# A change to a kernel

A Trainium2 kernel in raw Bass. Each change is traced through the code before it is run; then its result is given, and at the end why.

## The inputs

From the reference program:

~~~python
D_MODEL = 1024
BATCH = 1
SEQ = 1024
DEPTH = 1
DEC_BATCH = 1
DEC_SEQ = 32
PAST_LEN = 128
CHUNK = 64
Q_BLOCK = 128
RET_HEADS = 4
RET_DK = 128
RET_DV = 256
DA_HEADS = 4
DA_DK = 128
DA_DV = 256
D_FF = 2816
CONV_W = 3
PLE_DIM = 256
ROPE_THETA = 10000.0
EPS = 1e-6
RET_QK = RET_HEADS * RET_DK
RET_V = RET_HEADS * RET_DV
DA_QK = DA_HEADS * 2 * DA_DK
DA_V = DA_HEADS * DA_DV
IN_WIDTHS = (RET_QK, RET_QK, RET_V, RET_V, DA_QK, DA_QK, DA_V, D_MODEL, D_MODEL)
D_IN = sum(IN_WIDTHS)
SPLIT_IDX = [int(v) for v in np.cumsum(IN_WIDTHS)[:-1]]
kernel_name = 'hybrid_retention_diffattn_stream_step'
_drawn_inputs = setup_inputs
def setup_inputs(seed: int = 0) -> dict:
    key = jax.random.key(seed)
    ks = iter(jax.random.split(key, 32))
    def nrm(shape, scale):
        return jax.random.normal(next(ks), shape, jnp.float32) * scale
    def gain(shape):
        return 1.0 + nrm(shape, 0.02)
    return {
        'x_prompt': nrm((BATCH, SEQ, D_MODEL), 1.0),
        'x_sample': nrm((DEC_BATCH, DEC_SEQ, D_MODEL), 1.0),
        'cache_k': nrm((DEPTH, DEC_BATCH, PAST_LEN, DA_HEADS, 2, DA_DK), 1.0),
        'cache_v': nrm((DEPTH, DEC_BATCH, PAST_LEN, DA_HEADS, DA_DV), 1.0),
        'state_ret': nrm((DEPTH, DEC_BATCH, RET_HEADS, RET_DK, RET_DV), 0.3),
        'state_conv': nrm((DEPTH, DEC_BATCH, CONV_W - 1, 2 * D_FF), 1.0),
        'p_prompt': nrm((DEPTH, BATCH, SEQ, PLE_DIM), 1.0),
        'p_sample': nrm((DEPTH, DEC_BATCH, DEC_SEQ, PLE_DIM), 1.0),
        'g_mix': gain((DEPTH, D_MODEL)),
        'w_in': nrm((DEPTH, D_MODEL, D_IN), D_MODEL ** -0.5),
        'g_qn': gain((DEPTH, DA_DK)),
        'g_kn': gain((DEPTH, DA_DK)),
        'lam_q1': nrm((DEPTH, DA_DK), 0.1),
        'lam_k1': nrm((DEPTH, DA_DK), 0.1),
        'lam_q2': nrm((DEPTH, DA_DK), 0.1),
        'lam_k2': nrm((DEPTH, DA_DK), 0.1),
        'g_dnorm': gain((DEPTH, DA_DV)),
        'w_ret_br': nrm((DEPTH, RET_V, D_MODEL), RET_V ** -0.5),
        'w_da_br': nrm((DEPTH, DA_V, D_MODEL), DA_V ** -0.5),
        'w_out': nrm((DEPTH, D_MODEL, D_MODEL), D_MODEL ** -0.5),
        'g_ffn': gain((DEPTH, D_MODEL)),
        'w_up': nrm((DEPTH, D_MODEL, 2 * D_FF), D_MODEL ** -0.5),
        'conv_w': nrm((DEPTH, CONV_W, 2 * D_FF), CONV_W ** -0.5),
        'conv_b': nrm((DEPTH, 2 * D_FF), 0.02),
        'w_down': nrm((DEPTH, D_FF, D_MODEL), D_FF ** -0.5),
        'g_ple': gain((DEPTH, D_MODEL)),
        'w_ple_gate': nrm((DEPTH, D_MODEL, D_MODEL), D_MODEL ** -0.5),
        'w_ple': nrm((DEPTH, PLE_DIM, D_MODEL), PLE_DIM ** -0.5),
    }
def setup_inputs(seed=0):
    import zlib
    import numpy as np
    out = dict(_drawn_inputs(seed))
    spreads = {}
    factors = {'g_qn': 6.474, 'g_dnorm': 6.877, 'g_ffn': 2.92, 'conv_b': 4.584, 'g_ple': 8.0}
    for name, (base, spread) in spreads.items():
        noise = np.random.default_rng([zlib.crc32(name.encode()), seed]).standard_normal(out[name].shape)
        drawn = base * np.exp(spread * noise) if base else spread * noise
        out[name] = __import__('jax').numpy.asarray(drawn.astype(out[name].dtype))
    for name, factor in factors.items():
        out[name] = (out[name] * factor).astype(out[name].dtype)
    return out
~~~

## The kernel

This version passes the check below. Parts that the changes do not touch are left out, as marked.

~~~python
import math
from contextlib import ExitStack
import concourse.bass as bass
from concourse import mybir
F32 = mybir.dt.float32
F32R = mybir.dt.float32r
ALU = mybir.AluOpType
ACT = mybir.ActivationFunctionType
AX_X = mybir.AxisListType.X
P = 128
D = 1024
KT = D // P
NP = 1024
NS = 32
NT = NP + NS
PAST = 128
TILES = NP // P + 1
LAST = TILES - 1
THIRD = NT // 3
HEADS = 4
DK, DV = 128, 256
# ... lines 22 to 24 left out
UW = NT + 2 * GAP
# ... lines 26 to 31 left out
C_RQ, C_RK, C_RV, C_RG, C_DQ, C_DK, C_DV, C_GA = 0, 512, 1024, 2048, 3072, 4096, 5120, 6144
GATES = 24
FIRST = 12
# ... lines 35 to 45 left out
EARLY = 2
RET_GATE_SLOT, DIFF_GATE_SLOT = 3, 6
L_B1 = TILES
# ... lines 49 to 58 stand in the diff
    return P if i < LAST else NS
def kernel_program(nc, t):
    with ExitStack() as ctx:
# ... lines 62 to 70 left out
        a_hi = sb("a_hi", [P, KT * NT], F32R)
        a_lo_at = -(-nc.sbuf_base // 32) * 32
        a_lo = sb("a_lo", [P, KT * NT], F32R)
        a_pre = nc.alloc_sbuf_tensor_at("a_pre", [P, KT * NT], F32, offset=a_lo_at)
        full = sb("full", [P, KT * NT])
        scr = sb("scr", [P, 6 * UW])
# ... lines 77 to 84 left out
        ps = ctx.enter_context(nc.psum_tensor("ps", [P, 8, 512], F32))
        gates_d = dram("gates_d", [GATES, P, NT])
        o_d = dram("o_d", [16, P, NT])
        xt_d = dram("xt_d", [KT, P, NT])
        hid_d = dram("hid_d", [FT, P, NT])
        def ahi(k):
            return a_hi[:, k * NT:(k + 1) * NT]
        def alo(k):
            return a_lo[:, k * NT:(k + 1) * NT]
        def apre(k):
            return a_pre[:, k * NT:(k + 1) * NT]
        def x(k):
            return full[:, k * NT:(k + 1) * NT]
        def row(j, n=NT):
            return scr[:, j * UW:j * UW + n]
# ... lines 100 to 106 left out
        xin = scr[:, 0:3 * D].rearrange("p (b n) -> p b n", b=3)
        vecs = scr[:, 3 * D:3 * D + 4 * P].rearrange("p (b n) -> p b n", b=4)
        xn = scr[:, 3 * D + 4 * P:5 * D + 4 * P].rearrange("p (b n) -> p b n", b=2)
        a_pre_k = a_pre[:, :].rearrange("p (k n) -> p k n", k=KT)
        a_lo_k = a_lo[:, :].rearrange("p (k n) -> p k n", k=KT)
        a_hi_k = a_hi[:, :].rearrange("p (k n) -> p k n", k=KT)
        class Carve:
            def __init__(self, tensor, words):
                self.tensor, self.words, self.at = tensor, words, 0
            def take(self, n):
                self.at += n
                assert self.at <= self.words
                return self.tensor[:, self.at - n:self.at]
        f, s = Carve(full, KT * NT), Carve(scr, 6 * UW)
        cos = f.take(8 * 64).rearrange("p (t c) -> p t c", t=8)
        sin = f.take(8 * 64).rearrange("p (t c) -> p t c", t=8)
        gqk = f.take(2 * P).rearrange("p (g c) -> p g c", g=2)
        mask = f.take(2 * P)
# ... lines 125 to 130 stand in the diff
        rope_b = s.take(512)
        qk = s.take(2 * 512).rearrange("p (b n) -> p b n", b=2)
        e0 = s.take(1024)
        e1 = s.take(1024)
        a_w = s.take(1024)
        q_t = s.take(2 * 2 * P).rearrange("p (b m n) -> p b m n", b=2, m=2)
# ... lines 137 to 143 stand in the diff
        q_d = k_t[:, 1, 512:768].rearrange("p (b n) -> p b n", b=2)
        gate_row = scr[:, 512 + 2 * 512 + 1024:512 + 2 * 512 + 1024 + NT]
        s_p, s_s = e0[:, 0:DV], e0[:, DV:2 * DV]
        names = """const_in gain_in vec_in xt_st gain_tr gain_ev vec_tr vec_ev lam_m lam_s lam_e lam_d
            x_tr x_ev_a x_ev_d xs_done xr_done xi_done xn_done xn_tr tail_x gate_part gate_ev gate_sig a_used hid_used sq_done ssq_done ssq_bc rms_rt rms_inv g_scaled
            w_begun tail_begun pre_done hi_done lo_done w_hi_done down_hi w_split acc_done acc_free
            head_const head_in ret_proj rope_m rope_done kd_done v_done qk_tr qk_ev qd_done
            sc_done sm_done o_done kv_done state_done o_sq o_rt o_inv o_nrm ot_tr ot_ev s_out
# ... lines 152 to 157 left out
        S = {n: sem(n) for n in names.split()}
# ... lines 159 to 161 left out
        side_in = [sem(f"side_in{j}") for j in range(3)]
        hid_in = [sem(f"hid_in{j}") for j in range(len(HID_GROUPS) - 1)]
        gate_st = [sem(f"gate_st{j}") for j in range(2)]
        ot_st = [sem(f"ot_st{j}") for j in range(2)]
# ... lines 166 to 181 left out
        def side(q):
            return row(3 + q % 3) if q >= 4 else full[:, k_t_at + q * NT:k_t_at + (q + 1) * NT]
# ... lines 184 to 209 left out
        def _(sp):
# ... lines 211 to 223 left out
            for at, n, name in ((0, 8, "g_mix"), (8, 8, "g_ffn"), (16, 8, "g_ple"), (24, 2, "g_dnorm")):
                sp.dma_start(vecs[at:at + n, 0, :], t[name][0].rearrange("(r c) -> r c", c=P)).then_inc(S["gain_in"], 16)
# ... lines 226 to 244 left out
            for h in range(HEADS):
                at = (C_RQ + h * DK, C_RK + h * DK, C_RV + h * DV, C_RV + h * DV + P, gate_column(FIRST + h))
# ... lines 247 to 266 left out
            for g in range(4):
                sp.wait_ge(S["a_used"], USED_UP + -(-hid_group(g)[1] * THIRD // NT))
# ... lines 269 to 283 left out
        def _(pool):
            def split(before, j, slot, words=8 * P, others=0):
# ... lines 286 to 289 left out
                pool.tensor_scalar(hi, raw, 1.0, 0.0, ALU.mult, ALU.add).then_inc(S["w_hi_done"], 1)
# ... lines 291 to 356 left out
        def _(pe):
# ... lines 358 to 361 left out
            def bank_piece(n, slot, k, c):
                at = slice(k * NT + c * THIRD, k * NT + (c + 1) * THIRD)
# ... lines 364 to 372 left out
            def first_pair(n, slot, ready, by_thirds):
                if by_thirds:
                    for c in range(3):
                        for m in range(2):
                            for k in range(KT):
                                if m == 0:
                                    pe.wait_ge(S["lo_done"], ready + c * KT + k + 1)
# ... lines 380 to 382 left out
                else:
                    for k in range(KT):
                        pe.wait_ge(S["lo_done"], ready + k + 1)
# ... lines 386 to 398 left out
            def first_gate_third(c, tiles):
                pe.wait_ge(S["w_split"], 1)
                pe.wait_ge(S["lo_done"], tiles)
# ... lines 402 to 404 left out
            for step in range(TILES + 1):
# ... lines 406 to 413 left out
                if i >= 0:
                    pe.wait_ge(S["xn_done"], i + 1)
                    if i >= 1:
                        pe.wait_ge(S["pre_done"], i)
# ... lines 418 to 428 left out
            pe.wait_ge(S["pre_done"], TILES)
# ... lines 430 to 443 left out
            def gate_third(bank, slot, c):
                for k in range(KT):
                    at = slice(k * NT + c * THIRD, k * NT + (c + 1) * THIRD)
# ... lines 447 to 461 left out
            with pe.Fori(0, HEADS) as h:
                c9 = h * TILES
                for step in range(TILES + 4):
# ... lines 465 to 499 left out
                    if 0 <= i < TILES:
# ... lines 501 to 504 left out
                        pe.wait_ge(S["qd_done"], c9 + (i + 1))
                        if i >= 1:
# ... lines 507 to 513 stand in the diff
                        if i:
                            last = pe.matmul(out, q_d[:, i % 2, 0:r], s_p if i < LAST else s_s, start=False, stop=True)
                        last.then_inc(S["o_done"], 1)
# ... lines 517 to 519 left out
                    if 0 <= i < TILES:
                        r = rows(i)
                        pe.wait_ge(S["o_nrm"], c9 + (i + 1))
                        if i >= 1:
                            pe.wait_ge(S["ot_ev"], c9 + i)
# ... lines 525 to 528 left out
                        last.then_inc(S["ot_tr"], 1)
                pe.wait_ge(S["ot_ev"], c9 + TILES)
# ... lines 531 to 696 left out
            def down_piece(m, k):
                slot = (U_DOWN + 3 * m + k // 8) % SLOTS
                at = slice(k * THIRD, (k + 1) * THIRD)
                return three(ps[:, (m + 6) % 8, 0:THIRD], (wk(w_hi, slot, k % 8), wk(w_lo, slot, k % 8)),
                             (a_hi[:, at], a_lo[:, at]), k == 0, k == FT - 1)
            with pe.Fori(0, 3) as third:
                pe.wait_ge(S["down_free"], third * 8 + 2)
                for k in range(FT):
                    if k % 8 == 0:
                        pe.wait_ge(S["w_split"], third * 24 + (U_DOWN + 3 + k // 8 + 1))
                    pe.wait_ge(S["lo_done"], third * FT + (L_DOWN + k + 1))
# ... lines 708 to 732 left out
            def ple_transposes(b):
                for i in range(2 * b, min(2 * b + 2, TILES)):
                    r = rows(i)
                    for k in range(2):
                        at = (2 * k + i % 2) * P
# ... lines 738 to 757 left out
            def gate_product(m):
# ... lines 759 to 762 left out
                else:
                    pe.wait_ge(S["rms_rt"], 6)
                    for c in range(3):
                        for k in range(KT):
                            pe.wait_ge(S["lo_done"], L_PLE + c * KT + k + 1)
                            last = bank_piece(1, PG_SLOTS[0], k, c)
                    last.then_inc(S["acc_done"], 1)
            def ple_product(m):
# ... lines 771 to 775 left out
                for k in range(2):
                    at = k * 512 + (m % 4) * P
# ... lines 778 to 791 left out
        def _(act):
            full_k = full[:, :].rearrange("p (k n) -> p k n", k=KT)
            for step in range(TILES + 2):
# ... lines 795 to 813 left out
                if i >= 0:
                    r = rows(i)
                    act.wait_ge(S["pre_done"], i + 1)
                    act.activation(a_hi_k[:, :, i * P:i * P + r], a_pre_k[:, :, i * P:i * P + r],
                                   ACT.Copy).then_inc(S["hi_done"], 1)
            act.wait_ge(S["x_ev_a"], TILES)
            act.wait_ge(S["x_ev_d"], TILES)
            act.dma_start(xt_d.rearrange("k p n -> p k n"), full_k).then_inc(S["xt_st"], 16)
            act.wait_ge(S["lam_s"], 1)
            act.activation(lamt[:, 6:8], ps[:, 6, 0:2], ACT.Exp).then_inc(S["lam_e"], 1)
            def roots_of_means(n, before):
                for c in range(3):
                    act.wait_ge(S["ssq_bc"], before + c + 1)
                    act.activation(third_of(row(0), c), acc(n)[:, c, :], ACT.Sqrt, bias=eps[:, 0:1],
                                   scale=1.0 / D).then_inc(S["rms_rt"], 1)
            def hi_of_scaled(pre0):
                for c in range(3):
                    for k in range(KT):
                        act.wait_ge(S["pre_done"], pre0 + c * KT + k + 1)
                        act.activation(third_of(ahi(k), c), third_of(apre(k), c),
                                       ACT.Copy).then_inc(S["hi_done"], 1)
            def gate(before, j, func, ring=True):
# ... lines 836 to 838 left out
                act.activation(thirds(row(3 + j)), acc(j), func).then_inc(S["acc_free"], 1)
                act.wait_ge(S["acc_free"], before + (j + 1))
                act.dma_start(gates_d[bass.ds(before + j, 1)].rearrange("k p n -> p (k n)"), row(3 + j)).then_inc(gate_st[j], 16)
# ... lines 842 to 846 left out
            with act.Fori(4, FIRST // 2) as g:
                for j in range(2):
                    gate(g * 2, j, ACT.Copy)
# ... lines 850 to 852 left out
            act.wait_ge(S["lo_done"], TILES)
# ... lines 854 to 862 left out
                               scale=1.0 / dim[1]).then_inc(done, 1)
            with act.Fori(0, HEADS) as h:
# ... lines 865 to 870 stand in the diff
                        r = rows(i)
                        act.wait_ge(S["ret_proj"], c9 + (i + 1))
                        act.copy(v_tok[0:r, i, :], ps[0:r, i % 3, 2 * P:4 * P]).then_inc(S["v_done"], 1)
                    i = step - 1
                    if 0 <= i < TILES:
# ... lines 876 to 880 left out
                        act.copy(qk_t[:, i % 2, :].rearrange("p (m n) -> p m n", m=2)[:, :, 0:r],
                                 ps[:, 4, 0:2 * P].rearrange("p (m n) -> p m n", m=2)[:, :, 0:r]).then_inc(S["qk_ev"], 1)
                    i = step - 3
                    if 0 <= i < TILES:
                        r, b = rows(i), i % 2
                        act.wait_ge(S["o_done"], c9 + (i + 1))
                        if i >= 2:
                            act.wait_ge(S["ot_tr"], c9 + (i - 1))
# ... lines 889 to 894 left out
                        act.activation(o_n[0:r, b, :], ps[0:r, 6, 0:DV], ACT.Copy,
                                       scale=st[0:r, 4 + b:5 + b]).then_inc(S["o_nrm"], 1)
# ... lines 897 to 907 stand in the diff
                for i, s_x, name in ((LAST - 1, s_p, "ret_prompt"), (LAST, s_s, "ret_sample")):
                    act.wait_ge(S["state_done"], c9 + (i + 1))
                    act.dma_start(t[name][0, 0][bass.ds(h, 1)].rearrange("h p c -> p (h c)"), s_x).then_inc(S["s_out"], 16)
                act.wait_ge(S["acc_free"], h + (FIRST + 1))
                act.dma_start(gates_d[bass.ds(h + FIRST, 1)].rearrange("k p n -> p (k n)"), gate_row).then_inc(gate_st[0], 16)
                act.wait_ge(gate_st[0], h * 16 + (FIRST // 2 * 16 + 16))
                act.wait_ge(S["s_out"], h * 32 + 32)
                act.wait_ge(ot_st[0], h * (16 * 5) + 16 * 5)
# ... lines 916 to 926 stand in the diff
                act.dma_start(v_tok[:, TILES, :], t["cache_v"][0, 0][:, bass.ds(h, 1)].rearrange("t h d -> t (h d)")).then_inc(S["d_in"], 16)
                for step in range(DIFF_STEPS):
# ... lines 929 to 935 stand in the diff
                        act.wait_ge(S["pv_done"], c9 + (i + 1))
                        if i >= 1:
# ... lines 938 to 941 left out
                    if 0 <= i < TILES:
# ... lines 943 to 946 left out
                        for m in range(4):
                            if m == 3:
                                act.wait_ge(S["pb_done"], c9 + (i + 1))
                            bank, at = (2 * b, m * P) if m < 3 else (2 * b + 1, 0)
                            act.activation(nrm[0:r, m * P:(m + 1) * P], ps[0:r, bank, at:at + P], ACT.Square,
# ... lines 952 to 959 left out
                    if 0 <= i < TILES:
# ... lines 961 to 964 left out
                        act.copy(v_tok[0:r, i, :], ps[0:r, 2 * b + 1, P:3 * P]).then_inc(S["d_v"], 1)
                        act.wait_ge(S["d_v"], c9 + (i + 1))
                        out = t["new_v_prompt"][0, 0, i * P:(i + 1) * P] if i < LAST else t["new_v_sample"][0, 0]
                        act.dma_start(out[:, bass.ds(h, 1)].rearrange("t h d -> t (h d)"), v_tok[0:r, i, :]).then_inc(S["v_st"], 16)
                    i = step - 4
                    if 0 <= i < TILES:
                        r, b = rows(i), i % 2
                        act.wait_ge(S["do_inv"], c9 + (i + 1))
                        act.activation(o_n[0:r, b, :], ps[0:r, 7, 0:DV], ACT.Copy,
                                       scale=st[0:r, 4 + b:5 + b]).then_inc(S["do_nrm"], 1)
                    i = step - 5
                    if 0 <= i < TILES:
# ... lines 977 to 980 left out
                        for m in range(2):
                            act.activation(o_t[:, b, m, 0:r], ps[:, 7, (2 + m) * P:(2 + m) * P + r], ACT.Copy,
                                           scale=cols[:, 24 + m:25 + m]).then_inc(S["dot_ev"], 1)
                        act.wait_ge(S["dot_ev"], h * (2 * TILES) + 2 * (i + 1))
                        act.dma_start(o_d[bass.ds(h * 2 + 8, 2), :, i * P:i * P + r].rearrange("m p n -> p m n"),
                                      o_t[:, b, :, 0:r]).then_inc(dot_st[b], 16)
# ... lines 987 to 996 left out
                    if 0 <= i < TILES:
# ... lines 998 to 1000 left out
                        act.dma_start(out[:, bass.ds(h, 1)].rearrange("t h m d -> t (h m d)"), qk[0:r, b, 2 * P:4 * P]).then_inc(k_st[b], 16)
# ... lines 1002 to 1007 left out
                    for n in (2 * (step - TILES - 1), 2 * (step - TILES - 1) + 1):
                        if 0 <= n < 6:
                            wait_piece(act, h, n, S["acc_free"], S["gate_ev"])
                            out = gates_d[bass.ds(h * 2 + (A_DIFF + n // 3), 1), :, n % 3 * THIRD:(n % 3 + 1) * THIRD]
                            act.dma_start(out.rearrange("k p n -> p (k n)"), gate_piece(n)).then_inc(part_st[n % 2], 16)
# ... lines 1013 to 1023 stand in the diff
                for sems in (k_st, dot_st):
                    act.wait_ge(sems[0], h * (16 * 5) + 16 * 5)
                    act.wait_ge(sems[1], h * (16 * 4) + 16 * 4)
# ... lines 1027 to 1051 stand in the diff
                else:
# ... lines 1053 to 1083 stand in the diff
                    load_residual(2)
                reused(k, USED_B2, A_OUT)
                act.wait_ge(S["x_add"], k + 1)
                act.activation(ahi(k), x(k), ACT.Copy).then_inc(S["hi_done"], 1)
            for m in range(7):
                act.wait_ge(S["acc_free"], A_OUT + m + 1)
                if m >= 2:
# ... lines 1091 to 1097 stand in the diff
                else:
                    act.wait_ge(S["acc_free"], A_UP)
                act.wait_ge(S["ssq_done"], 6)
                act.activation(third_of(row(1), c), third_of(x(7), c), ACT.Square).then_inc(S["sq_done"], 1)
            roots_of_means(0, 0)
            hi_of_scaled(PRE_FFN)
            def conv_input(u, n, before, free):
# ... lines 1105 to 1107 left out
                act.copy(u[:, GAP:GAP + 2 * THIRD].rearrange("p (c n) -> p c n", c=2), src[:, 0:2, :])
                act.copy(u[:, GAP + 2 * THIRD:GAP + NP], src[:, 2, 0:NP - 2 * THIRD])
                act.copy(u[:, 2 * GAP + NP:UW], src[:, 2, NP - 2 * THIRD:THIRD]).then_inc(S["acc_free"], 1)
            def silu_of(j):
                act.wait_ge(S["u_free"], j * 2 + 3)
                act.activation(row(1, CW), row(1, CW), ACT.Silu).then_inc(S["silu_done"], 1)
            def store_hidden(j):
                act.wait_ge(S["hid_done"], j + 2)
                out = hid_d[bass.ds(j, 1)].rearrange("k p n -> p (k n)")
                act.dma_start(out[:, 0:NP], row(5, NP)).then_inc(S["hid_st"], 16)
                act.dma_start(out[:, NP:NT], row(5, CW)[:, NP + GAP:CW]).then_inc(S["hid_st"], 16)
            def hi_of_hidden(g, third):
                act.wait_ge(hid_in[g], third * 16 + 16)
                for k in range(*hid_group(g)):
                    cut = slice(k * THIRD, (k + 1) * THIRD)
                    act.activation(a_hi[:, cut], a_pre[:, cut], ACT.Copy).then_inc(S["hi_done"], 1)
# ... lines 1124 to 1149 left out
            def weights_hi(third, m, following):
                for j in range(3 * m + 8, 3 * m + 11):
                    if j < 24 or following:
# ... lines 1153 to 1155 left out
                        act.activation(w_hi[:, slot, 0:words], w_raw[:, j % RAW, 0:words],
                                       ACT.Copy).then_inc(S["down_hi"], 1)
# ... lines 1158 to 1176 left out
            def ple_hi_part(b):
                act.wait_ge(S["down_done"], 24)
                act.wait_ge(S["ple_tr"], b + 1)
                act.activation(ple_part(ple_hi, b), ple_block(b), ACT.Copy).then_inc(S["ple_hi"], 1)
# ... lines 1181 to 1190 left out
            for m in range(9):
                if m < 8:
# ... lines 1193 to 1195 left out
                    act.activation(thirds(row(0)), acc(1), ACT.Sigmoid).then_inc(S["sig_done"], 1)
                if m:
# ... lines 1198 to 1200 left out
                    for part in range(3):
# ... lines 1202 to 1205 left out
                        else:
                            act.copy(y_tok[0:NS, b, LAST, :], ps[0:NS, 6, 0:P]).then_inc(S["y_ev"], 1)
# ... lines 1208 to 1215 left out
        def _(dve):
# ... lines 1217 to 1223 left out
            for step in range(TILES + 3):
                i = step
                if i < TILES:
# ... lines 1227 to 1230 left out
                    dve.tensor_scalar(xn[0:r, b, :], xin[0:r, i % 3, :], st[0:r, 4 + b:5 + b], None,
                                      ALU.mult).then_inc(S["xn_done"], 1)
# ... lines 1233 to 1236 left out
                if 0 <= i < TILES:
                    r = rows(i)
                    dve.wait_ge(S["xn_tr"], i + 1)
                    dve.tensor_tensor(a_pre_k[:, :, i * P:i * P + r],
                                      ps[:, 5:7, :].rearrange("p b (k c) -> p (b k) c", k=4)[:, :, 0:r],
                                      cols[:, 0:KT].unsqueeze(2).broadcast_to([P, KT, r]), ALU.mult).then_inc(S["pre_done"], 1)
                i = step - 3
                if 0 <= i < TILES:
                    r = rows(i)
                    at = slice(i * P, i * P + r)
                    dve.wait_ge(S["hi_done"], i + 1)
                    dve.tensor_tensor(a_lo_k[:, :, at], a_pre_k[:, :, at], a_hi_k[:, :, at].bitcast(F32),
                                      ALU.subtract).then_inc(S["lo_done"], 1)
            dve.wait_ge(S["vec_in"], 16 * 10)
            dve.tensor_tensor(lamt[:, 4:6], lamt[:, 0:2], lamt[:, 2:4], ALU.mult).then_inc(S["lam_m"], 1)
# ... lines 1252 to 1255 left out
            dve.tensor_scalar(cols[:, 24:26], cols[:, 24:26], 1.0 - LAM_INIT, None, ALU.mult).then_inc(S["vec_ev"], 1)
# ... lines 1257 to 1263 left out
            def lo_part(k, src, split0):
                dve.wait_ge(S["hi_done"], split0 + k + 1)
                dve.tensor_tensor(alo(k), src, ahi(k).bitcast(F32), ALU.subtract).then_inc(S["lo_done"], 1)
            def norm_and_split(g, split0, norms):
                pieces = [(c, k) for c in range(3) for k in range(KT)]
                for n in range(len(pieces) + 2):
                    if n < len(pieces):
                        c, k = pieces[n]
                        inv = third_of(row(0), c)
# ... lines 1273 to 1276 left out
                        dve.scalar_tensor_tensor(third_of(apre(k), c), third_of(x(k), c),
                                                 cols[:, g + k:g + k + 1], inv, ALU.mult, ALU.mult).then_inc(S["pre_done"], 1)
                    if n >= 2:
                        c, k = pieces[n - 2]
                        dve.wait_ge(S["hi_done"], split0 + n - 1)
                        dve.tensor_tensor(third_of(alo(k), c), third_of(apre(k), c), third_of(ahi(k), c).bitcast(F32),
                                          ALU.subtract).then_inc(S["lo_done"], 1)
            dve.wait_ge(S["head_const"], 5 * 16)
            dve.tensor_scalar(gqk[:, 0, :], gqk[:, 0, :], DK ** -0.5, None, ALU.mult).then_inc(S["g_scaled"], 1)
            def rotate(src, i, groups, prods, before_p, before_o, done, in_place):
# ... lines 1287 to 1291 left out
                dve.tensor_tensor(bb[:, :, 0, :], x4[:, :, 1, :], sn, ALU.mult).then_inc(prods, 1)
                dve.tensor_tensor(bb[:, :, 1, :], x4[:, :, 0, :], sn, ALU.mult).then_inc(prods, 1)
                if in_place:
                    dve.wait_ge(prods, before_p + 2)
                dve.tensor_tensor(a.rearrange("p g s c -> p (g s) c"), src.rearrange("p (g c) -> p g c", c=DK // 2),
                                  bcast(cos[0:r, ti, :], 2 * groups), ALU.mult).then_inc(prods, 1)
                dve.wait_ge(prods, before_p + 3)
                out = qk[0:r, i % 2, 0:groups * P].rearrange("p (g s c) -> p g s c", g=groups, s=2)
                dve.tensor_tensor(out[:, :, 0, :], a[:, :, 0, :], bb[:, :, 0, :], ALU.subtract).then_inc(done, 1)
# ... lines 1301 to 1307 stand in the diff
                        if c < 2:
                            dve.wait_ge(S["gate_part"], h * 2 + (c + 1))
# ... lines 1310 to 1315 left out
                    if i < TILES:
# ... lines 1317 to 1329 left out
                        dve.tensor_scalar(kd[0:r, i % 3, :], qk[0:r, i % 2, P:2 * P], hc[0:r, c:c + 1], None,
                                          ALU.mult).then_inc(S["kd_done"], 1)
                    i = step - 1
                    if 0 <= i < TILES:
# ... lines 1334 to 1337 left out
                        dve.tensor_tensor(q_d[:, i % 2, 0:r], qk_t[:, i % 2, 0:r], hc[:, P:P + r],
                                          ALU.mult).then_inc(S["qd_done"], 1)
                    i = step - 2
                    if 0 <= i < TILES:
                        r = rows(i)
                        dve.wait_ge(S["sc_done"], c9 + (i + 1))
                        dve.tensor_tensor(s_m[0:r, i % 2, 0:r], ps[0:r, 5, 0:r], hc[0:r, 0:r],
                                          ALU.mult).then_inc(S["sm_done"], 1)
                    i = step - 3
                    if 0 <= i < TILES:
# ... lines 1348 to 1351 left out
                        else:
                            s_x, c = (s_p, 2 * P + 2) if i < LAST else (s_s, 2 * P + 3)
                            dve.wait_ge(S["state_done"], c9 + i)
                            dve.scalar_tensor_tensor(s_x, s_x, hc[:, c:c + 1], ps[:, 7, 0:DV],
# ... lines 1356 to 1361 stand in the diff
                c9 = h * TILES
                for step in range(DIFF_STEPS):
# ... lines 1364 to 1371 left out
                    if step == TILES:
                        dve.wait_ge(S["dc_tr"], h + 1)
                        dve.tensor_copy(k_t[:, :, NT:NT + PAST],
# ... lines 1375 to 1396 left out
                    if 0 <= i < TILES:
# ... lines 1398 to 1401 left out
                        for m in range(4):
                            bank, at = (2 * b, m * P) if m < 3 else (2 * b + 1, 0)
                            if m == 3:
                                dve.wait_ge(S["d_v"], c9 + (i + 1))
                            dve.scalar_tensor_tensor(nrm[0:r, m * P:(m + 1) * P], ps[0:r, bank, at:at + P],
                                                     st[0:r, 36 + 4 * b + m:37 + 4 * b + m], gqk[0:r, m // 2, :],
                                                     ALU.mult, ALU.mult).then_inc(S["d_nrm"], 1)
# ... lines 1409 to 1425 left out
                    if 0 <= i < TILES:
# ... lines 1427 to 1431 left out
                        dve.tensor_tensor(r1, r1, lam[0:r, :], ALU.mult).then_inc(S["r_lam"], 1)
                        dve.wait_ge(S["r_lam"], c9 + (i + 1))
                        dve.tensor_scalar(e1[0:r, 0:keys], e1[0:r, 0:keys], r1, None, ALU.mult).then_inc(S["t_done"], 1)
# ... lines 1435 to 1439 left out
                        dve.scalar_tensor_tensor(a_w[0:r, 0:keys], e0[0:r, 0:keys], st[0:r, 32 + 2 * b:33 + 2 * b],
                                                 e1[0:r, 0:keys], ALU.mult, ALU.subtract).then_inc(S["a_done"], 1)
# ... lines 1442 to 1448 left out
                        dve.tensor_copy(q_t[:, b, :, 0:r], v4[:, 0:2, 0:r]).then_inc(S["d_ev"], 1)
                        dve.tensor_copy(k_t[:, :, i * P:i * P + r], v4[:, 2:4, 0:r]).then_inc(S["d_ev"], 1)
# ... lines 1451 to 1482 stand in the diff
                    dve.wait_ge(S["x_add"], m - 1)
                else:
                    dve.wait_ge(S["lo_done"], L_B1 + KT)
                dve.tensor_tensor(thirds(row(1 + m % 2)), acc(m), thirds(side(q)), ALU.mult).then_inc(S["acc_free"], 1)
                dve.wait_ge(S["acc_free"], A_B2 + m + 1)
                dve.tensor_tensor(x(m), x(m), row(1 + m % 2), ALU.add).then_inc(S["x_add"], 1)
            dve.wait_ge(S["x_add"], 8)
            lo_part(7, x(7), L_OUT)
# ... lines 1491 to 1497 stand in the diff
                    dve.tensor_tensor(thirds(x(m)), acc(m), thirds(side(q)), ALU.add).then_inc(S["acc_free"], 1)
                elif m == 7:
                    for c in range(3):
                        last = dve.tensor_tensor(third_of(x(7), c), acc(7)[:, c, :], third_of(side(q), c), ALU.add)
                        last.then_inc(S["tail_x" if c < 2 else "acc_free"], 1)
                if 2 <= m < 8:
                    add_squares(row(0), row(1), m, m - 2 if m > 2 else None)
            for c in range(3):
                add_squares(third_of(row(0), c), third_of(row(1), c), 8 + c, 6)
            norm_and_split(8, L_FFN, 0)
            dve.wait_ge(S["acc_free"], A_UP)
            dve.wait_ge(S["lo_done"], L_DOWN)
            dve.memset(u_g[:, 0:GAP], 0.0).then_inc(S["u_free"], 1)
            dve.memset(u_v[:, 0:GAP], 0.0).then_inc(S["u_free"], 1)
            dve.memset(row(5, 2), 0.0).then_inc(S["hid_done"], 1)
            dve.wait_ge(S["hid_done"], 1)
            dve.memset(row(5, 2), 0.0).then_inc(S["hid_st"], 32)
            def conv(j, half):
                u, c = ((u_g, row(1, CW)), (u_v, row(2, CW)))[half]
                def col(w):
                    return convc[:, w, bass.ds(j + half * FT, 1)]
                dve.wait_ge(S["u_free"], j * 2 + (half + 1))
                dve.tensor_copy(u[:, GAP + NP:2 * GAP + NP], convs[:, :, bass.ds(j + half * FT, 1)].rearrange("p w a -> p (w a)")).then_inc(S["u_pad"], 1)
                dve.wait_ge(S["acc_free"], j * 2 + (A_UP + half + 1))
                at = (3 + half) * UW + NP
                ends = scr[:, at:at + 2 * (NS + GAP)].rearrange("p (a b) -> p a b", a=2)[:, :, 0:GAP]
                dve.tensor_copy(u_last[:, bass.ds(j + half * FT, 1), :].rearrange("p a (s w) -> p (a s) w", w=GAP),
# ... lines 1525 to 1527 left out
                dve.tensor_scalar(c, u[:, 2:2 + CW], col(2), col(3), ALU.mult, ALU.add).then_inc(S["conv_t"], 1)
                dve.wait_ge(S["conv_t"], j * 4 + (2 * half + 1))
                dve.scalar_tensor_tensor(c, u[:, 1:1 + CW], col(1), c, ALU.mult, ALU.add).then_inc(S["conv_t"], 1)
                dve.wait_ge(S["conv_t"], j * 4 + (2 * half + 2))
                dve.scalar_tensor_tensor(c, u[:, 0:CW], col(0), c, ALU.mult, ALU.add).then_inc(S["u_free"], 1)
            def hidden(j):
# ... lines 1534 to 1536 left out
                dve.tensor_tensor(row(5, CW), row(1, CW), row(2, CW), ALU.mult).then_inc(S["hid_done"], 1)
            def lo_of_hidden(g, third):
                for k in range(*hid_group(g)):
                    cut = slice(k * THIRD, (k + 1) * THIRD)
                    dve.wait_ge(S["hi_done"], third * FT + (L_DOWN + k + 1))
                    dve.tensor_tensor(a_lo[:, cut], a_pre[:, cut], a_hi[:, cut].bitcast(F32),
                                      ALU.subtract).then_inc(S["lo_done"], 1)
# ... lines 1544 to 1584 left out
            for m in range(8):
# ... lines 1586 to 1589 left out
                dve.tensor_tensor(thirds(row(1)), acc(0), thirds(row(0)), ALU.mult).then_inc(S["y_mul"], 1)
                dve.wait_ge(S["y_mul"], m + 1)
                dve.tensor_tensor(x(m), x(m), row(1), ALU.add).then_inc(S["y_done"], 1)
# ... lines 1593 to 1634 left out
~~~

## The check

Each version is built for the chip and then run in the instruction-level simulator with its race detector on. The run must end, and the outputs must be finite and agree with the reference within bounds. A version can fail by a data race, a semaphore race, a deadlock, NaN or inf, wrong values, a read of memory that it has not written, or a refusal by the build. The simulator fills memory that was never written with NaN and refuses most reads of bytes that still belong to an earlier tile.

## Change 1, to the kernel above

~~~diff
--- before.py
+++ after.py
@@ -49,10 +49,11 @@
 L_B2, L_OUT, L_FFN = L_B1 + 8, L_B1 + 16, L_B1 + 24
 L_DOWN = L_FFN + 24
 L_PLE = L_DOWN + 3 * FT
-PRE_B1, PRE_FFN, PRE_PLE = TILES, TILES + 8, TILES + 32
+PRE_FFN, PRE_PLE = TILES, TILES + 24
 USED_B1, USED_B2, USED_UP = 0, 7, 14
 PG_SLOTS = (6, 7, 3)
 HID_GROUPS = (0, 3, 7, 11, 16, FT)
+Q_A, Q_GA, Q_B, Q_GB, Q_X = 0, 8, 16, 24, 32
 SSQ_DOWN = 9
 HC = 2 * P + 4
 def rows(i):
@@ -125,6 +126,7 @@
         k_t_at = f.at
         k_t = f.take(2 * (NT + PAST)).rearrange("p (m n) -> p m n", m=2)
         v_tok = f.take((TILES + 1) * DV).rearrange("p (t c) -> p t c", t=TILES + 1)
+        nrm_at = f.at
         nrm = f.take(512)
         a_t = f.take(1024).rearrange("p (b n) -> p b n", b=8)
         kc = f.take(2 * P)
@@ -137,7 +139,9 @@
         o_n = s.take(2 * DV).rearrange("p (b n) -> p b n", b=2)
         o_t = s.take(2 * DV).rearrange("p (b m n) -> p b m n", b=2, m=2)
         st = s.take(48)
-        hc = full[:, 1536 + 2368 + 2560 + 512:1536 + 2368 + 2560 + 512 + HC]
+        at = nrm_at + 256
+        gates_h = (scr[:, 3616:3616 + NT], full[:, at:at + NT])
+        hc = full[:, at + NT:at + NT + HC]
         kd = k_t[:, 0, 0:3 * P].rearrange("p (b n) -> p b n", b=3)
         s_m = k_t[:, 0, 384:640].rearrange("p (b n) -> p b n", b=2)
         qk_t = k_t[:, 1, 0:512].rearrange("p (b n) -> p b n", b=2)
@@ -507,7 +511,7 @@
                             pe.wait_ge(S["o_nrm"], c9 + i)
                             pe.wait_ge(S["state_done"], c9 + i)
                         else:
-                            pe.wait_ge(S["head_in"], h * 32 + 32)
+                            pe.wait_ge(S["head_in"], h * 64 + 64)
                         begun(i)
                         out = ps[0:r, 6, 0:DV]
                         last = pe.matmul(out, s_m[0:r, i % 2, 0:r], v_tok[0:r, i, :], start=True, stop=i == 0)
@@ -865,6 +869,8 @@
                 c9 = h * TILES
                 act.dma_start(hc, t["c_ret"][bass.ds(h, 1)].rearrange("h p c -> p (h c)")).then_inc(S["head_in"], 16)
                 act.dma_start(s_s, t["state_ret"][0, 0][bass.ds(h, 1)].rearrange("h p c -> p (h c)")).then_inc(S["head_in"], 16)
+                for m in range(2):
+                    act.dma_start(gates_h[m], gates_d[bass.ds(h * 2 + m, 1)].rearrange("k p n -> p (k n)")).then_inc(S["head_in"], 16)
                 for step in range(TILES + 4):
                     i = step
                     if i < TILES:
@@ -897,11 +903,6 @@
                     i = step - 4
                     if 0 <= i < TILES:
                         r, b = rows(i), i % 2
-                        act.wait_ge(S["ot_tr"], c9 + (i + 1))
-                        if i >= 2:
-                            act.wait_ge(ot_st[b], h * (16 * (5 - b)) + 16 * (i // 2))
-                        act.copy(o_t[:, b, :, 0:r],
-                                 ps[:, 3, 0:2 * P].rearrange("p (m n) -> p m n", m=2)[:, :, 0:r]).then_inc(S["ot_ev"], 1)
                         act.wait_ge(S["ot_ev"], c9 + (i + 1))
                         act.dma_start(o_d[bass.ds(h * 2, 2), :, i * P:i * P + r].rearrange("m p n -> p m n"),
                                       o_t[:, b, :, 0:r]).then_inc(ot_st[b], 16)
@@ -916,11 +917,9 @@
                 act.wait_ge(ot_st[1], h * (16 * 4) + 16 * 4)
             def load_side(q, src):
                 act.dma_start(side(q), src).then_inc(side_in[q % 3], 16)
-            def b1_source(q):
-                return o_d[q // 2] if q % 2 == 0 else gates_d[q // 2]
             def branch_a_hi(k):
-                act.wait_ge(S["pre_done"], PRE_B1 + k + 1)
-                act.activation(ahi(k), row(2 - k % 2), ACT.Copy).then_inc(S["hi_done"], 1)
+                act.wait_ge(side_in[(Q_A + k) % 3], 16 * ((Q_A + k) // 3 + 1))
+                act.activation(ahi(k), side(Q_A + k), ACT.Copy).then_inc(S["hi_done"], 1)
             def diff_head(h, final):
                 c9 = h * TILES
                 act.dma_start(kc, t["cache_k"][0, 0][:, bass.ds(h, 1)].rearrange("t h m d -> t (h m d)")).then_inc(S["d_in"], 16)
@@ -929,7 +928,7 @@
                     if final and step == TILES + 2:
                         act.wait_ge(S["s1_done"], HEADS * TILES)
                         for q in range(2):
-                            load_side(q, b1_source(q))
+                            load_side(q, o_d[q])
                     i = step - 4
                     if 0 <= i < TILES:
                         r, b = rows(i), i % 2
@@ -1013,11 +1012,13 @@
                     if final and step == TILES + 3:
                         act.wait_ge(S["v_st"], HEADS * (16 * TILES))
                         for q in range(2, 4):
-                            load_side(q, b1_source(q))
+                            load_side(q, o_d[q])
                 if final:
-                    load_side(4, b1_source(4))
+                    load_side(4, o_d[4])
                     act.wait_ge(S["acc_done"], GATES)
-                    branch_a_hi(0)
+                    for k in range(4):
+                        branch_a_hi(k)
+                    load_side(6, o_d[6])
                 act.wait_ge(part_st[0], h * 48 + 48)
                 act.wait_ge(part_st[1], h * 48 + 48)
                 act.wait_ge(S["v_st"], h * (16 * TILES) + 16 * TILES)
@@ -1027,25 +1028,21 @@
             with act.Fori(0, HEADS - 1) as h:
                 diff_head(h, False)
             diff_head(HEADS - 1, True)
-            load_side(5, b1_source(5))
-            for k in range(KT):
-                if k:
-                    branch_a_hi(k)
-                for q in (2 * k + 2, 2 * k + 3):
-                    if 5 < q < 16:
-                        load_side(q, b1_source(q))
+            load_side(5, o_d[5])
+            for k in range(4, KT):
+                branch_a_hi(k)
+                act.wait_ge(S["lo_done"], L_B1 + k + 1)
+                load_side(k + 3, o_d[7] if k == 4 else gates_d[k + 3])
             def sigmoid_of(q):
                 act.wait_ge(side_in[q % 3], 16 * (q // 3 + 1))
                 act.activation(side(q), side(q), ACT.Sigmoid).then_inc(S["gate_sig"], 1)
             for m in range(3):
-                load_side(16 + m, gates_d[8 + m])
-            for m in range(3):
-                sigmoid_of(16 + m)
+                sigmoid_of(Q_GA + m)
             for m in range(3, 8):
                 act.wait_ge(S["acc_free"], A_B1 + m - 2)
-                load_side(16 + m, gates_d[8 + m])
+                load_side(Q_GA + m, gates_d[8 + m])
                 if m >= 4:
-                    sigmoid_of(16 + m - 1)
+                    sigmoid_of(Q_GA + m - 1)
             def reused(k, used, done):
                 if k < KT - 1:
                     act.wait_ge(S["a_used"], used + k + 1)
@@ -1053,31 +1050,30 @@
                     act.wait_ge(S["acc_done"], done)
             def load_branch_b(k):
                 act.wait_ge(S["acc_free"], A_B1 + 6 + k)
-                load_side(24 + k, o_d[8 + k])
+                load_side(Q_B + k, o_d[8 + k])
             load_branch_b(0)
-            sigmoid_of(23)
+            sigmoid_of(Q_GA + 7)
             load_branch_b(1)
             for k in range(KT):
                 if k == 2:
                     load_branch_b(2)
                 reused(k, USED_B1, A_B2)
-                act.wait_ge(side_in[(24 + k) % 3], 16 * ((24 + k) // 3 + 1))
-                act.activation(ahi(k), side(24 + k), ACT.Copy).then_inc(S["hi_done"], 1)
+                act.wait_ge(side_in[(Q_B + k) % 3], 16 * ((Q_B + k) // 3 + 1))
+                act.activation(ahi(k), side(Q_B + k), ACT.Copy).then_inc(S["hi_done"], 1)
                 act.wait_ge(S["lo_done"], L_B2 + k + 1)
-                q = 27 + k
-                load_side(q, o_d[8 + k + 3] if q < 32 else gates_d[16 + q - 32])
+                load_side(Q_B + k + 3, o_d[8 + k + 3] if k < 5 else gates_d[16 + k - 5])
             for m in range(3):
-                sigmoid_of(32 + m)
+                sigmoid_of(Q_GB + m)
             for m in range(3, 8):
                 act.wait_ge(S["acc_free"], A_B2 + m - 2)
-                load_side(32 + m, gates_d[16 + m])
+                load_side(Q_GB + m, gates_d[16 + m])
                 if m >= 4:
-                    sigmoid_of(32 + m - 1)
+                    sigmoid_of(Q_GB + m - 1)
             def load_residual(m):
                 act.wait_ge(S["acc_free"], A_B2 + 6 + m)
-                load_side(40 + m, xt_d[m])
+                load_side(Q_X + m, xt_d[m])
             load_residual(0)
-            sigmoid_of(39)
+            sigmoid_of(Q_GB + 7)
             load_residual(1)
             for k in range(KT):
                 if k == 7:
@@ -1091,7 +1087,7 @@
                     act.wait_ge(S["ssq_done"], m - 1)
                 act.activation(row(1) if m else row(0), x(m), ACT.Square).then_inc(S["sq_done"], 1)
                 if m < 5:
-                    load_side(43 + m, xt_d[3 + m])
+                    load_side(Q_X + 3 + m, xt_d[3 + m])
             for c in range(3):
                 if c < 2:
                     act.wait_ge(S["tail_x"], c + 1)
@@ -1301,7 +1297,7 @@
                 dve.tensor_tensor(out[:, :, 1, :], a[:, :, 1, :], bb[:, :, 1, :], ALU.add).then_inc(done, 1)
             with dve.Fori(0, HEADS) as h:
                 c9 = h * TILES
-                dve.wait_ge(S["head_in"], h * 32 + 32)
+                dve.wait_ge(S["head_in"], h * 64 + 64)
                 for step in range(TILES + 4):
                     c = step - TILES - 1
                     if 0 <= c < 3:
@@ -1356,6 +1352,16 @@
                                                      ALU.mult, ALU.add).then_inc(S["state_done"], 1)
                         dve.wait_ge(S["o_rt"], c9 + (i + 1))
                         dve.reciprocal(st[0:r, 4 + b:5 + b], st[0:r, 2 + b:3 + b]).then_inc(S["o_inv"], 1)
+                    i = step - 4
+                    if 0 <= i < TILES:
+                        r, b = rows(i), i % 2
+                        dve.wait_ge(S["ot_tr"], c9 + (i + 1))
+                        if i >= 2:
+                            dve.wait_ge(ot_st[b], h * (16 * (5 - b)) + 16 * (i // 2))
+                        for m in range(2):
+                            last = dve.tensor_tensor(o_t[:, b, m, 0:r], ps[:, 3, m * P:m * P + r],
+                                                     gates_h[m][:, i * P:i * P + r], ALU.mult)
+                        last.then_inc(S["ot_ev"], 1)
                 dve.wait_ge(S["ot_ev"], c9 + TILES)
             dve.wait_ge(S["g_scaled"], 1)
             with dve.Fori(0, HEADS) as h:
@@ -1451,32 +1457,25 @@
                 dve.wait_ge(S["dot_ev"], h * (2 * TILES) + 2 * TILES)
                 dve.wait_ge(part_st[0], h * 48 + 48)
                 dve.wait_ge(part_st[1], h * 48 + 48)
-            for k in range(KT + 1):
-                if k < KT:
-                    for q in (2 * k, 2 * k + 1):
-                        dve.wait_ge(side_in[q % 3], 16 * (q // 3 + 1))
-                    if k >= 2:
-                        dve.wait_ge(S["lo_done"], L_B1 + k - 1)
-                    dve.tensor_tensor(row(2 - k % 2), side(2 * k), side(2 * k + 1), ALU.mult).then_inc(S["pre_done"], 1)
-                if k:
-                    lo_part(k - 1, row(2 - (k - 1) % 2), L_B1)
+            for k in range(KT):
+                lo_part(k, side(Q_A + k), L_B1)
             for m in range(8):
                 if m == 7:
                     for k in range(2):
-                        lo_part(k, side(24 + k), L_B2)
-                q = 16 + m
+                        lo_part(k, side(Q_B + k), L_B2)
+                q = Q_GA + m
                 dve.wait_ge(S["gate_sig"], m + 1)
                 dve.wait_ge(S["acc_done"], A_B1 + m + 1)
                 dve.tensor_tensor(thirds(x(m)), acc(m), thirds(side(q)), ALU.mult).then_inc(S["acc_free"], 1)
             for k in range(2, KT):
-                lo_part(k, side(24 + k), L_B2)
+                lo_part(k, side(Q_B + k), L_B2)
             for m in range(8):
                 if m == 7:
                     for k in range(7):
                         if k == 0:
                             dve.wait_ge(S["x_add"], 7)
                         lo_part(k, x(k), L_OUT)
-                q = 32 + m
+                q = Q_GB + m
                 dve.wait_ge(S["gate_sig"], 8 + m + 1)
                 dve.wait_ge(S["acc_done"], A_B2 + m + 1)
                 if m >= 2:
@@ -1491,7 +1490,7 @@
             dve.wait_ge(S["lo_done"], L_OUT + KT)
             for m in range(9):
                 if m < 8:
-                    q = 40 + m
+                    q = Q_X + m
                     dve.wait_ge(side_in[q % 3], 16 * (q // 3 + 1))
                     dve.wait_ge(S["acc_done"], A_OUT + m + 1)
                 if m < 7:
~~~

### Trace

1. The diff, hunk by hunk.
- Constants: `PRE_B1` goes, `PRE_FFN` 17→9, `PRE_PLE` 41→33; new `Q_A..Q_X` = 0, 8, 16, 24, 32.
- `nrm_at = f.at` is recorded.
- New `gates_h`, one view in `scr` and one in `full`; `hc` moves.
- PE: `head_in` wait becomes `h*64+64`.
- ACT retention loop: two DMAs `gates_d[2h+m]` → `gates_h[m]` on `head_in`.
- ACT: copy of bank 3 into `o_t` removed, with its `ot_tr` and `ot_st` waits.
- ACT: `b1_source` removed; `branch_a_hi` reads `side(k)` after `side_in`.
- `diff_head` final: loads of `o_d[0..4]`, `o_d[6]`, four `branch_a_hi`.
- ACT after the heads: `o_d[5]`, loop k=4..7, renumbered sigmoid and side loads.
- DVE: `head_in` wait; new product bank 3 × `gates_h` → `o_t`, incrementing `ot_ev`.
- DVE: branch-1 product removed (8 `pre_done`); `lo_part` reads `side(k)`; renumbering.

2. Layout, in words. NT=1056, UW=1060 (GAP=2, from `u[:, 2:2 + CW]` and CONV_W=3; the defining line is left out). `full`: k_t_at=1536, k_t to 3904, v_tok to 6464=`nrm_at`, nrm to 6976, a_t to 8000, kc to 8256. The old `hc` offset 1536+2368+2560+512=6976 agrees. New: `gates_h[1]`=[6720,7776), `hc`=[7776,8036), below 8448. `kd`, `s_m`, `qk_t`, `q_d` lie in k_t. Which retention temporary uses `nrm` is in left-out lines; only a use beyond 256 words would meet 6720.

3. `scr`: rope_b [0,512), qk [512,1536), e0 [1536,2560), e1 [2560,3584), a_w [3584,4608), q_t [4608,5120), o_n [5120,5632), o_t [5632,6144), st [6144,6192). `gate_row` is [2560,3616). `gates_h[0]`=[3616,4672) starts exactly after it and ends before o_n; a_w and q_t appear only in the differential heads. Retention buffers are clear of it.

4. Is `gates_h[0]` clear of earlier users? row(3)=[3180,4236), row(4)=[4240,5296). `gate()` writes `row(3 + j)` on ACT and stores it by DMA to `gates_d[before + j]` with `.then_inc(gate_st[j], 16)`. The new loads at h=0 write over both rows and read `gates_d[0]`, `gates_d[1]`. The Trainium skill, "DMA: Bandwidth & Descriptors", states that two DMAs on one queue are not ordered; the completion semaphore must be awaited before the dependent one is issued. So a wait on `gate_st[0]` and `gate_st[1]` is needed before the `Fori`. The printed line there is `act.wait_ge(S["lo_done"], TILES)`; lines 850–862 are left out. The printed `gate_st[0]` wait comes at the end of each head. One fact from printed code: `s_s`=[1792,2048) and `hc` do not overlap rows 3 and 4, whereas `gate_row`, o_n [5120,…) and qk-side buffers do or are reached later, so the old code needed such a wait only somewhere before those uses. The question stays open on unseen lines.

5. Gate indices. FIRST=12: gates 0..11 are stored before retention. Old `b1_source` paired `o_d[k]` with `gates_d[k]`, k=0..7. The store `o_d[ds(h*2,2)]` takes `o_t[:, b, m]`, so m pairs with `gates_d[2h+m]`: h=3 gives 6, 7. Both layouts are feature by token. The values match the old product.

6. `head_in`: four DMAs of 16 per head; waits 64, 128, 192, 256. Can head h+1 increments meet head h waits? ACT issues them after its end-of-head waits on `s_out` and `ot_st`, which follow DVE and PE work behind their `head_in` waits. Write-after-read on `gates_h`: ACT waits `ot_ev ≥ c9+9` at i=8 before the next head; that increment is on DVE's last product. `hc` is last read for `state_done`, awaited at `c9+9`.

7. The new DVE product. One PSUM input, one SBUF input, fp32 SBUF output; the Trainium skill, "PSUM — Partial Sum Buffer", allows at most one PSUM tensor input, which is met. The removed waits reappear: `ot_tr ≥ c9+i+1`, and `ot_st[b]`. h=0: i=2 waits 16 on b=0, i=3 waits 16 on b=1, i=8 waits 64; h=1, i=2: 80+16. Stores per head are 5 and 4, matching. Only m=1 increments `ot_ev`; the PSUM page gives VectorE's queue as strict FIFO, and the two writes are disjoint. PE's next transposes wait `ot_ev ≥ c9+i`. Other users of bank 3 are in left-out lines; DVE's gate evacuation at steps 10–12 now shares the engine with this read, so no two-engine collision arises between them.

8. Deadlock in that loop? DVE step s, i=s−4, needs `ot_tr` from PE, needing `o_nrm` i+1 from ACT step s−1, needing `o_inv` from DVE step s−1. All earlier. `ot_st` for i−2 is issued at ACT step s−2 after `ot_ev` from DVE step s−2. ACT step s waits `ot_ev` from DVE step s, whose earlier parts need `v_done`/`qk_ev`/`o_rt` of ACT step s, issued before that wait. No cycle appears.

9. `side_in` counts. sem0: q=0,3,6,9; sem1: 1,4,7,10; sem2: 2,5,8. Issue order: 0,1,2,3,4, then `branch_a_hi(0..3)`, 6, 5, hi(4), 7, hi(5), 8, hi(6), 9, hi(7), 10.

10. Can different increments meet one wait? `branch_a_hi(0)` waits `side_in[0] ≥ 16`. Before it, on the same ACT stream, `load_side(0, o_d[0])` (step 11) and `load_side(3, o_d[3])` (step 12) both increment `side_in[0]` by 16. Among the waits printed between them is `act.wait_ge(S["v_st"], …)`, another DMA's semaphore. Likewise `branch_a_hi(1)` waits `side_in[1] ≥ 16` with q=1 and q=4 both issued. The DMA page warns of precisely this: a shared semaphore can reach 16 from the later transfer's early engines.

11. What ordered this in the old code? DVE k=0 waited `side_in[0] ≥ 16`, `side_in[1] ≥ 16`, and ACT issued q=3 and q=4 before `branch_a_hi(0)`, the first printed link back. So the passing code has the same pairs and thresholds: q=0 and q=3 on sem0, q=1 and q=4 on sem1. The old waiter was DVE, and its k=1 waited 32. The new waiter is ACT, which always reaches the wait after both loads are issued. The waits on `v_st` and `acc_done ≥ GATES` say nothing of q=0 landing before q=3. The wait at 16 is therefore ambiguous, and the read of `side(0)` is not tied to its own load. The suspicion stands, tempered by the old pattern passing.

12. Remaining slots. `load_side(6)` writes row(3) [3180,4236) before the `part_st` waits. Old q=6 came after those waits. Gate pieces stored under `part_st` have an unseen address; q=4 (row 4) was already early, q=5 (row 5, over o_n/o_t/st) stays late. Whether pieces lie in e1/a_w is left out. q=7,8,9,10 reuse rows of q=4,5,6,7 after `lo_done ≥ L_B1+k+1`: closed. q=7 follows hi(4)'s wait of 32 on sem1; q=6 follows hi(3)'s 32.

13. Later renumbering shifts by 8. Q_GA+m reuses Q_GA+m−3 after `acc_free ≥ A_B1+m−2`; Q_B+0=16 reuses 13 (m=5) after `A_B1+6`. Thresholds: q=16 waits 16·6=96 on sem1 (1,4,7,10,13,16). `pre_done`: 9 then 24 gives 33. `branch_a_hi` overwrites `a_hi` after `acc_done ≥ GATES`; `lo_part` follows `hi_done`.

14. Weighing. No deadlock, build or value fault shows. The one fault on printed lines is step 10: ACT's waits at 16 with two loads outstanding per semaphore. Against it, the old DVE waits had the same counts and passed, where the first load had likely landed well before the second was issued; that timing is unchanged by the diff. Steps 4 and 12 rest on unseen lines; in step 4 a missing wait would be a data race. The riskiest new access is `load_side(6, o_d[6])` into row(3), with `side_in[0]` closed by hi(3)'s wait of 32 and earlier readers by `acc_done ≥ GATES`. The forecast is a narrow pass, with a data race the main alternative.

Verdict before the run: it passes the check (chance of passing: 52 in 100).

### Result

The version passed the check.

## Why change 1 passed

A near version failed with a semaphore race:

~~~text
SemaphoreRace: Activation (I-10183) waits for semaphore $231 side_in0 >= 32, which can be met by Activation (I-10166) (incremented it to 32) and also by Activation (I-10167) (incremented it to 48): on hardware the wait may pass after either.
~~~

From that version to this one:

~~~diff
--- before.py
+++ after.py
@@ -1012,5 +1012,5 @@
                     if final and step == TILES + 3:
                         act.wait_ge(S["v_st"], HEADS * (16 * TILES))
-                        for q in (2, 3, 6):
+                        for q in range(2, 4):
                             load_side(q, o_d[q])
                 if final:
@@ -1019,4 +1019,5 @@
                     for k in range(4):
                         branch_a_hi(k)
+                    load_side(6, o_d[6])
                 act.wait_ge(part_st[0], h * 48 + 48)
                 act.wait_ge(part_st[1], h * 48 + 48)
~~~

The weakest place is `side_in[0]`, which counts the loads q=0, 3, 6 (`side_in[q % 3]`, 16 each). `branch_a_hi(3)` waits for 16·(3//3+1)=32. In the passing version `load_side(6, o_d[6])` stands after `for k in range(4): branch_a_hi(k)` on ACT's stream, so at that wait only q=0 and q=3 are issued and 32 means both landed.

The near version issued `for q in (2, 3, 6)`: q=3 and q=6 back to back on one semaphore. The message names two Activation increments, to 32 (I-10166) and to 48 (I-10167), the second and third increments of `side_in[0]`, which by the count are q=3 and q=6, and the wait `side_in0 >= 32` (I-10183), the threshold of `branch_a_hi(3)`. The rule comes from the message and from the Trainium skill, "DMA: Bandwidth & Descriptors": with two DMAs in flight on one semaphore, the later one's engine completions can fill the count before the earlier has landed. `side(3)` could then be read stale on a chip (not run).

The waits at 16, with q=0/q=3 and q=1/q=4 issued, were not flagged, even in the near version, where that wait comes first. The kernel before the change had the same pairs on DVE. What orders them, if anything, is not shown by the message. The simulator pass leaves that open for the chip.

The trace in hindsight. Step 14 decided it: it named `load_side(6, o_d[6])` as the riskiest access and the wait of 32 in `branch_a_hi(3)` as what closes `side_in[0]`, the line the near version broke. Step 9's issue order recounts correctly.

Step 11's conclusion that the wait at 16 is ambiguous, and step 14's naming of step 10 as the one fault on printed lines, did not hold in the simulator: the detector that reported the wait at 32 in the near version passed those waits.

Step 11's suspicion about the waits at 16 was not borne out; the trace set it aside on the old pattern passing and on likely timing, a guess, not a closing line. Steps 2, 4, 7 and 12 rested on left-out lines (`nrm` use, `gate_st` waits before the retention loop, bank 3 users, gate-piece address); the pass settles them for the simulator only.

To carry over. When DMA loads that share a rotating completion semaphore are renumbered or moved earlier, list for each wait the loads already issued on that semaphore, and check that the next load is ordered after the wait for the previous full count, or after the increments which that wait counts.
